# A change to a kernel

A Trainium2 kernel in Tile. Each change is traced through the code before it is run; then its result is given, and at the end why.

## The inputs

From the reference program:

~~~python
D_MODEL = 1024
BATCH = 1
SEQ = 256
DEPTH = 2
DEC_BATCH = 1
DEC_SEQ = 1024
PAST_LEN = 256
GRID_W = 64
N_EVEN = (DEPTH + 1) // 2
N_ODD = DEPTH // 2
EPS = 1e-6
ROPE_BASE = 10000.0
NEG_INF = -1e30
Q_BLOCK = 128
A_HEADS = 16
A_KV_HEADS = 4
A_HEAD_DIM = 64
A_WIDTH = A_HEADS * A_HEAD_DIM
A_KV_WIDTH = A_KV_HEADS * A_HEAD_DIM
WINDOW = 128
BLOCK = 128
B_HEADS = 4
B_HEAD_DIM = 256
B_WIDTH = B_HEADS * B_HEAD_DIM
B_CHUNK = 64
B_CONV = 3
C_HEADS = 16
C_NOPE = 64
C_ROPE = 32
C_VDIM = 64
C_Q_RANK = 384
C_KV_RANK = 256
C_WIDTH = C_HEADS * C_VDIM
AB_SIZES = [A_WIDTH, A_KV_WIDTH, A_KV_WIDTH, A_WIDTH, B_WIDTH, B_WIDTH, B_WIDTH, B_WIDTH, B_WIDTH, 4 * B_HEADS]
AB_IN = sum(AB_SIZES)
AB_SPLITS = [sum(AB_SIZES[:i + 1]) for i in range(len(AB_SIZES) - 1)]
C_SIZES = [C_Q_RANK, C_KV_RANK, C_ROPE, C_WIDTH]
C_IN = sum(C_SIZES)
C_SPLITS = [sum(C_SIZES[:i + 1]) for i in range(len(C_SIZES) - 1)]
kernel_name = "hybrid_dit_swa_mlstm_mla_step"
F32 = jnp.float32
~~~

The reference program's inputs, by name, type and shape:

~~~text
x_prompt: float32 [1, 256, 1024]
x_sample: float32 [1, 1024, 1024]
cache_a_k: float32 [1, 1, 256, 4, 64]
cache_a_v: float32 [1, 1, 256, 4, 64]
state_b_mem: float32 [1, 1, 2, 4, 256, 256]
state_b_norm: float32 [1, 1, 2, 4, 256]
state_b_max: float32 [1, 1, 2, 4]
cache_c_kv: float32 [1, 1, 256, 256]
cache_c_krope: float32 [1, 1, 256, 32]
c: float32 [1, 1024]
c_ctx: float32 [1024]
norm_g: float32 [2, 1024]
w_mod: float32 [2, 1024, 3072]
b_mod: float32 [2, 3072]
w_in_ab: float32 [1, 1024, 7696]
sink_a: float32 [1, 16]
conv_b: float32 [1, 3, 2048]
gate_bias_b: float32 [1, 16]
norm_b: float32 [1, 1024]
w_out_ab: float32 [1, 2048, 1024]
w_in_c: float32 [1, 1024, 1696]
q_norm_c: float32 [1, 384]
w_qb_c: float32 [1, 384, 1536]
kv_norm_c: float32 [1, 256]
w_kvb_c: float32 [1, 256, 2048]
w_out_c: float32 [1, 1024, 1024]
final_norm: float32 [1024]
~~~

## The kernel

This version passes the check below. Parts that the changes do not touch are left out, as marked.

~~~python
# ... lines 1 to 4 stand in the diff
import concourse.bass as bass
import concourse.tile as tile
from concourse import mybir
F32 = mybir.dt.float32
F32R = mybir.dt.float32r
BF16 = mybir.dt.bfloat16
AF = mybir.ActivationFunctionType
ALU = mybir.AluOpType
AX = mybir.AxisListType
PSUM = bass.MemoryType.PSUM
DRAM = bass.MemoryType.DRAM
D = 1024
TS = 1024
TP = 256
T = TS + TP
PAST = 256
NT = T // 128
KD = D // 128
EPS = 1e-6
# ... lines 24 to 65 left out
class Kern:
    def __init__(self, tc, I, O, dbg):
        self.tc, self.nc, self.I, self.O, self.dbg = tc, tc.nc, I, O, dbg
        self.uid = 0
    def nm(self, s):
        self.uid += 1
        return f"{s}_{self.uid}"
    def mm(self, out, lhsT, rhs, start, stop):
        return self.nc.tensor.matmul(out, lhsT, rhs, start=start, stop=stop)
    def tr(self, out, in_):
        p = in_.shape[0]
        self.nc.tensor.transpose(out, in_, self.ident[:p, :p])
    def t(self, pool, shape, dt, tag, bufs=None):
        return pool.tile(shape, dt, tag=tag, name=self.nm(tag), **({"bufs": bufs} if bufs else {}))
    def set_psum(self, **banks):
        for p in getattr(self, "psum", {}).values():
            p.release()
        self.psum = {k: self.tc.alloc_tile_pool(name=self.nm("ps" + k), bufs=n, space=PSUM, reuse_waits="tile")
                     for k, n in banks.items()}
        for p in reversed(list(self.psum)):
            self.psum[p] = self.psum.pop(p)
    def bank(self, k):
        return self.t(self.psum[k], [128, 512], F32, k)
    def ps(self):
        return self.bank("mm" if "mm" in self.psum else "S")
    def psS(self):
        return self.bank("S")
    def psT(self):
        return self.bank("T")
    def psV(self):
        return self.bank("V")
    def dma(self, out, in_):
        f = lambda a: a.bitcast(F32) if a.dtype == F32R else a
        self.nc.sync.dma_start(f(out), f(in_))
    def dma_act(self, out, in_):
        self.nc.scalar.dma_start(out, in_)
def body(tc, I, O, dbg=None, stop_at=None):
    K = Kern(tc, I, O, dbg)
    with ExitStack() as ctx:
        K.const = ctx.enter_context(tc.tile_pool(name="const", bufs=1))
        K.dram = ctx.enter_context(tc.tile_pool(name="dram", bufs=1, space=DRAM))
        K.left = lambda n: tc.alloc_tile_pool(name=n, bufs=1, side="left", reuse_waits="tile")
        K.right = lambda n: tc.alloc_tile_pool(name=n, bufs=1, side="right", reuse_waits="tile")
        K.set_psum(S=6, T=2)
        setup_consts(K)
# ... lines 111 to 123 stand in the diff
    nc, c = K.nc, K.const
    small = c.tile([128, 6, 128], F32, tag="small", name="small")
    K.dma(small, K.I["k_small"].rearrange("p (a f) -> p a f", a=6))
    K.small = small
    K.ident = small[:, 0, :]
    K.mbf = c.tile([128, 3, 128], BF16, tag="mbf", name="mbf")
    nc.vector.tensor_copy(K.mbf[:, 0, :], small[:, 0, :])
    nc.vector.tensor_copy(K.mbf[:, 1:3, :], small[:, 4:6, :])
    K.vpad = c.tile([128, 2, 2], F32, tag="vpad", name="vpad")
    nc.vector.memset(K.vpad, 0.0)
    nc.vector.memset(K.vpad[:, 0, 0:1], 1.0)
    K.mhalf = c.tile([128, 1], F32, tag="mhalf", name="mhalf")
    nc.vector.memset(K.mhalf, -0.5)
def setup_cond(K, sp):
    nc, c = K.nc, K.const
    K.condT = c.tile([128, 16], F32, tag="condT", name="condT")
    crow = sp.tile([16, 128], F32, tag="crow", name="crow")
    cth = sp.tile([16, 128], F32, tag="cth", name="cth")
# ... lines 142 to 144 left out
    nc.vector.scalar_tensor_tensor(crow, cth, 1.0, crow, ALU.add, ALU.mult)
    ps = K.ps()
    K.tr(ps[:, 0:16], crow)
    nc.vector.tensor_copy(K.condT, ps[:, 0:16])
    K.cond4 = c.tile([128, KD, 4], F32R, tag="cond4", name="cond4")
    cv = K.condT.rearrange("p (c k) -> p k c", c=2)
    nc.vector.tensor_copy(K.cond4[:, :, 0:2], cv)
    nc.vector.tensor_sub(K.cond4[:, :, 2:4], cv, K.cond4[:, :, 0:2].bitcast(F32))
    grow = sp.tile([16, 128], F32, tag="grow", name="grow")
    K.dma(grow, K.I["norm_g"].rearrange("l (k p) -> (l k) p", p=128))
    K.gcol = c.tile([128, 16], F32, tag="gcol", name="gcol")
# ... lines 156 to 181 stand in the diff
    B = c.tile([128, 2, 8], F32, tag=f"B{l}", name=f"B{l}")
    for cd in range(2):
        nc.vector.tensor_copy(B[:, cd, :], mv[:, cd, 0, :])
        nc.vector.scalar_tensor_tensor(A[:, cd, :], mv[:, cd, 1, :], 1.0, K.gcol[:, l * 8:(l + 1) * 8],
                                       ALU.add, ALU.mult)
    K.A[l], K.Bm[l] = A, B
class ModBlock:
    def __init__(self, K, l, f0):
        self.K, self.l, self.f = K, l, slice(f0, f0 + 128)
    def load(self, depth):
        K = self.K
        self.w = load_w(K, K.mp, K.I["w_mod"][self.l], [(self.f.start, 128)], 2 * depth, 128, "m", 4, depth)
        self.bm = K.t(K.mp, [4, 128], F32, "bmod", depth)
        K.nc.vector.memset(self.bm, 0.0)
        K.dma(self.bm[0:2], K.I["b_mod"][self.l:self.l + 1, self.f].to_broadcast([2, 128]))
    def run(self):
        K, bm, w = self.K, self.bm, self.w
        ps = K.ps()
        for k in range(KD):
            for i in range(2):
                K.mm(ps[0:4, 0:128], K.cond4[:, k, :], w[k][i], k + i == 0, k + i == KD)
        K.nc.vector.scalar_tensor_tensor(bm, ps[0:4, 0:128], 0.5, bm, ALU.mult, ALU.add)
        K.dma(K.modd[self.l][:, self.f], bm)
class DenseBlock:
    def __init__(self, K, wp, cols, fn, *size, src="w_in_ab"):
        self.K, self.wp, self.cols, self.fn, self.size, self.src, self.w = K, wp, cols, fn, size, src, None
    def load(self):
        if self.w is None:
# ... lines 210 to 215 stand in the diff
    def ask(self, depth):
        while self.mods and len(self.asked) < depth:
# ... lines 218 to 224 stand in the diff
            if step:
                self.ask(depth)
            if self.blocks:
                self.blocks[0].load()
            for cost in b.run():
                self.t += cost
                if step and self.asked and self.t >= step:
# ... lines 232 to 237 stand in the diff
            self.ask(depth)
def mod_cols(K, l, sp):
    nc = K.nc
    rows = K.t(sp, [64, 128], F32, "modrow", 1)
    for a in range(4):
        K.dma(rows[a * 16:(a + 1) * 16, :], K.modd[l][a, 0:2 * D].rearrange("(k p) -> k p", p=128))
    ps = K.psT()
    K.tr(ps[:, 0:64], rows)
    mc = K.t(sp, [128, 64], F32, "modc", 1)
    nc.vector.tensor_copy(mc, ps[:, 0:64])
    nc.vector.tensor_add(mc[:, 0:32], mc[:, 0:32], mc[:, 32:64])
    mod_ab(K, l, mc[:, 0:32].rearrange("p (c a k) -> p c a k", c=2, a=2))
def gate_sum(K, l, sp):
    g = K.t(sp, [16, 2, 128], F32, "gsum", 1)
    for cd in range(2):
        for i in range(2):
            K.dma(g[cd * 8:cd * 8 + 8, i, :], K.modd[l][2 * i + cd, 2 * D:3 * D].rearrange("(k p) -> k p", p=128))
    K.nc.vector.tensor_add(g[:, 0, :], g[:, 0, :], g[:, 1, :])
    K.dma(K.gs[l], g[:, 0, :])
def gate_rows(K, p, l):
    return [gate_row(K, p, l, cd, f"gate{cd}") for cd in range(2)]
def gate_row(K, p, l, cd, tag="gate"):
    t = K.t(p, [128, D], F32, tag, 1)
    K.dma(t, K.gs[l][cd * 8:cd * 8 + 8, :].rearrange("k p -> (k p)").unsqueeze(0).to_broadcast([128, D]))
    return t
def rstd_of(K, pool, ss, n, eps, tag):
    nc = K.nc
    w = ss.shape[1]
    r = K.t(pool, [128, w], F32, tag, 4)
    nc.vector.tensor_scalar(r, ss, 1.0 / n, eps, ALU.mult, ALU.add)
    nc.gpsimd.tensor_tensor(r, r, K.mhalf.to_broadcast([128, w]), ALU.pow)
    return r
def hT_chunk(K, l, ci, xs_tiles, tmp_pool):
    nc = K.nc
    tok0, N = CHUNKS[ci]
    cd = 0 if ci < 2 else 1
    A, B = K.A[l], K.Bm[l]
    for k in range(KD):
        ps = K.psT()
        for i, xs in enumerate(xs_tiles):
            K.tr(ps[:, i * 128:(i + 1) * 128], xs[:, k * 128:(k + 1) * 128])
        t = K.t(tmp_pool, [128, 512], F32, "hT_t", 2)
        nc.vector.tensor_scalar(t[:, 0:N], ps[:, 0:N], A[:, cd, k:k + 1], B[:, cd, k:k + 1], ALU.mult, ALU.add)
        hh = K.hTh[ci][:, k, :]
        hl = K.hTl[ci][:, k, :]
        nc.scalar.copy(hh, t[:, 0:N])
        (nc.gpsimd if k % 3 == 2 else nc.vector).tensor_sub(hl, t[:, 0:N], hh.bitcast(F32))
def xT_chunk(K, ci, xs_tiles, pool):
    N = CHUNKS[ci][1]
    out = []
    for k in range(KD):
# ... lines 289 to 310 stand in the diff
    ss = K.t(pool, [128, 1], F32, "xss", 4)
    nc.scalar.activation(xs, x, AF.Square, accum_out=ss)
    r = rstd_of(K, pool, ss, D, EPS, "xr")
    nc.vector.tensor_scalar(xs, x, r[:, 0:1], None, ALU.mult)
    return xs
def x_src(K, tt):
    if tt < 8:
        return K.I["x_sample"][0, tt * 128:(tt + 1) * 128, :]
    return K.I["x_prompt"][0, (tt - 8) * 128:(tt - 7) * 128, :]
def chunk_of(tt):
    return (tt // 4, tt % 4) if tt < 8 else (2, tt - 8)
def load_w(K, wp, src, cols, bufs=8, width=256, tag="w", kt=2, fbufs=2):
    nc = K.nc
    F = sum(n for _, n in cols)
    out = []
    for a in range(0, KD, kt):
# ... lines 327 to 333 left out
        nc.scalar.copy(wh, wf)
# ... lines 335 to 337 left out
def proj_T(K, w, fs, ci, M=128):
    N = CHUNKS[ci][1]
    ps = K.ps()
    out = ps[0:M, 0:N]
    for k in range(KD):
        wh, wl = w[k]
        h, l = K.hTh[ci][:, k, :], K.hTl[ci][:, k, :]
        a, b = wh[:, fs:fs + M], wl[:, fs:fs + M]
        K.mm(out, a, h, k == 0, False)
        K.mm(out, a, l, False, False)
        K.mm(out, b, h, False, k == KD - 1)
    return ps
def proj_N(K, w, fs, F, tt):
    ci, i = chunk_of(tt)
    s = slice(i * 128, (i + 1) * 128)
    ps = K.ps()
    out = ps[:, 0:F]
    for k in range(KD):
        wh, wl = w[k]
        h, l = K.hTh[ci][:, k, s], K.hTl[ci][:, k, s]
        a, b = wh[:, fs:fs + F], wl[:, fs:fs + F]
        K.mm(out, h, a, k == 0, False)
        K.mm(out, h, b, False, False)
        K.mm(out, l, a, False, k == KD - 1)
# ... lines 362 to 364 left out
def rope(K, pool, ps, P, tok0, N, tab, rot, eng=None):
# ... lines 366 to 373 left out
def split_out(K, pool, src, P, N, scale, dh, dl, eng=None):
    nc = K.nc
    src = src[0:P, 0:N]
    h = K.t(pool, [128, 512], F32R, "so_h", 2)[0:P, 0:N]
    l = K.t(pool, [128, 512], F32R, "so_l", 2)[0:P, 0:N]
    if scale is None:
        nc.scalar.copy(h, src)
        (eng or nc.vector).tensor_sub(l, src, h.bitcast(F32))
    else:
        nc.scalar.mul(h, src, scale)
        nc.vector.scalar_tensor_tensor(l, src, scale, h.bitcast(F32), ALU.mult, ALU.subtract)
    K.dma(dh, h)
    K.dma(dl, l)
def vsplit_out(K, pool, src, ng, dst):
# ... lines 388 to 390 left out
    nc.scalar.copy(t[:, :, 0, :], s)
    nc.vector.tensor_sub(t[:, :, 1, :], s, t[:, :, 0, :].bitcast(F32))
    K.dma(dst, t)
def silu2_out(K, pool, ps, N, dst, tag="sz_th"):
# ... lines 395 to 397 left out
    nc.vector.scalar_tensor_tensor(th, th, 1.0, ps[:, 0:N], ALU.add, ALU.mult)
    K.dma(dst, th if len(dst.shape) == 2 else th.rearrange("p (c t) -> p c t", t=128))
def layer_ab(K):
    nc, I = K.nc, K.I
# ... lines 402 to 405 left out
    d["kh"], d["kl"] = [[dram([128, 1536], F32R, f"k{s}{j}") for j in range(2)] for s in "hl"]
    d["qh"], d["ql"] = [[dram([256, T], F32R, f"q{s}{g}") for g in range(4)] for s in "hl"]
    d["sza"] = [dram([256, T], F32, f"sza{g}") for g in range(4)]
    d["aT"] = [dram([KD, 128, 128], F32, f"aT{t}") for t in range(NT)]
    d["bT"] = [dram([KD, 128, 128], F32, f"bT{t}") for t in range(NT)]
    d["in"] = [dram([NT, 128, 1028], F32, f"in{h}") for h in range(4)]
    d["st"] = [dram([NT, 128, 1024], F32, f"st{h}") for h in range(4)]
    d["sd"] = [dram([NT, 128, 256], F32R, f"sd{h}") for h in range(4)]
    d["g"] = dram([4, NT, 2, 3, 128], F32, "grow")
    K.hTh, K.hTl = [], []
    hp = right("hT0")
    for ci, (t0, N) in enumerate(CHUNKS):
        K.hTh.append(hp.tile([128, KD, N], F32R, tag=f"hh{ci}", name=f"hTh{ci}"))
        K.hTl.append(hp.tile([128, KD, N], F32R, tag=f"hl{ci}", name=f"hTl{ci}"))
    wp = K.wp = right("w0")
    sp = left("start")
    setup_cond(K, sp)
# ... lines 423 to 443 stand in the diff
    for h in range(4):
        blocks += b_proj(K, wp, tp, h)
    mp = K.mp = left("mod")
    K.tp = gtp = left("gtmp")
    dense.run(1, 5.2, 2)
    gates(K, gp, gtp, gt)
    dense.run(5, 5.2, 2)
    dense.finish(2)
    gtp.release()
    mp.release()
# ... lines 454 to 469 stand in the diff
    K.dma(rtab, I["k_ropea"].rearrange("p (a t) -> p a t", a=2))
# ... lines 471 to 488 stand in the diff
    p = right("wo1")
# ... lines 490 to 510 stand in the diff
        K.hTh.append(hp.tile([128, KD, N], F32R, tag=f"hh{ci}", name=f"h1Th{ci}"))
        K.hTl.append(hp.tile([128, KD, N], F32R, tag=f"hl{ci}", name=f"h1Tl{ci}"))
    wp = K.w1 = right("w1")
    sp = right("cst")
    K.cblocks = c_blocks(K)
# ... lines 516 to 522 stand in the diff
        if i == CHUNKS[ci][1] // 128 - 1:
            hT_chunk(K, 1, ci, xst, sp)
            xst = []
    sp.release()
    p.release()
def load_wout(K, p, src, ks):
    nc = K.nc
    stage = [K.t(p, [128, D], F32, "o_y", 2) for _ in range(2)]
    out = [[p.tile([128, D], F32R, tag=f"{t}{i}", name=K.nm(t)) for t in ("woh", "wol")] for i in range(len(ks))]
    for i, (k, (wh, wl)) in enumerate(zip(ks, out)):
        wf = stage.pop(0) if stage else K.t(p, [128, D], F32, "o_y", 2)
        K.dma(wf, src[k * 128:(k + 1) * 128, :])
# ... lines 535 to 543 stand in the diff
    for src in srcs:
        n = sum(src[i + 2] - src[i + 1] for i in range(0, len(src), 3))
        a = K.t(p, [128, nk, 128], F32, "o_a", 2)[:, 0:n, :]
        o = 0
        for i in range(0, len(src), 3):
            m = src[i + 2] - src[i + 1]
            K.dma(a[:, o:o + m, :], src[i][src[i + 1]:src[i + 2]].rearrange("k p t -> p k t"))
            o += m
        ah = K.t(p, [128, nk, 128], F32R, "o_ah", 2)[:, 0:n, :]
        al = K.t(p, [128, nk, 128], F32R, "o_al", 2)[:, 0:n, :]
        nc.scalar.copy(ah, a)
        nc.vector.tensor_sub(al, a, ah.bitcast(F32))
        parts += [(ah[:, k, :], al[:, k, :]) for k in range(n)]
    last = len(parts) - 1
    for n in range(2):
        sl = slice(n * 512, (n + 1) * 512)
        ps = K.ps()
        for i, ((ah, al), (wh, wl)) in enumerate(zip(parts, wt)):
            K.mm(ps, ah, wh[:, sl], i == 0, False)
# ... lines 563 to 569 stand in the diff
    for tt in range(NT):
        ps = proj_N(K, wt, 0, 272, tt)
        blk = tt if tt < 8 else tt + 2
        vsplit_out(K, tp, ps[:, 0:256], 4, d["vhl"][blk])
        nc.vector.tensor_copy(gt[:, tt, :], ps[:, 256:272])
        if tt >= 8:
            v = K.t(tp, [128, 512], F32, "rp_s", 2)[:, 0:256]
            nc.vector.tensor_copy(v, ps[:, 0:256])
            K.dma(K.O["new_cache_a_v"][0, 0, (tt - 8) * 128:(tt - 7) * 128].rearrange("t g d -> t (g d)"), v)
        yield 3
# ... lines 580 to 583 left out
def a_keys(K, wt):
    nc, I, d, tp, rtab = K.nc, K.I, K.d, K.tp, K.rtab
    for j in range(2):
        for ci, (t0, N) in enumerate(CHUNKS):
            ps = proj_T(K, wt, j * 128, ci)
# ... lines 589 to 591 left out
            else:
# ... lines 593 to 595 left out
                pt = K.psT()
                for a in range(2):
                    K.tr(pt[:, a * 128:(a + 1) * 128], kr[:, a * 128:(a + 1) * 128])
                ko = K.t(tp, [128, 512], F32, "rp_s", 2)[:, 0:256].rearrange("p (a f) -> p a f", a=2)
                nc.vector.tensor_copy(ko, pt[:, 0:256].rearrange("p (a f) -> p a f", a=2))
                K.dma(
                    K.O["new_cache_a_k"][0, 0, :, 2 * j:2 * j + 2, :].rearrange("(a p) g d -> p a (g d)", p=128), ko)
            yield 5
        ck = K.t(tp, [128, 512], F32, "rp_s", 2)[:, 0:256].rearrange("p (a f) -> p a f", a=2)
        K.dma(ck, I["cache_a_k"][0, 0, :, 2 * j:2 * j + 2, :].rearrange("(a p) g d -> p a (g d)", p=128))
        pt = K.psT()
        for a in range(2):
            K.tr(pt[:, a * 128:(a + 1) * 128], ck[:, a, :])
        split_out(K, tp, pt[:, 0:256], 128, 256, 0.125, d["kh"][j][:, 1024:1280], d["kl"][j][:, 1024:1280])
def a_sinks(K, ap):
    nc = K.nc
    K.sink = ap.tile([128, 16], F32, tag="sink", name="sink")
    K.dma(K.sink, K.I["sink_a"].to_broadcast([128, 16]))
def a_proj(K, wp, g):
    d = K.d
    def q(wt):
        for ci, (t0, N) in enumerate(CHUNKS):
            for j in range(2):
                ps = proj_T(K, wt, j * 128, ci)
# ... lines 620 to 622 left out
                yield 5
    def z(wt):
        for ci, (t0, N) in enumerate(CHUNKS):
            for j in range(2):
                ps = proj_T(K, wt, j * 128, ci)
                silu2_out(K, K.tp, ps, N, d["sza"][g][j * 128:(j + 1) * 128, t0:t0 + N], "rp_s")
                yield 5
    return [DenseBlock(K, wp, [(o + g * 256, 256)], f, 6, 272) for o, f in ((O_QA, q), (O_ZA, z))]
def a_attn(K, ap, g):
# ... lines 632 to 634 left out
    for nm in ("kh", "kl"):
# ... lines 636 to 638 left out
        kk.append(t)
# ... lines 640 to 642 left out
    for b in range(NT):
        ts_ = slice(b * 128, (b + 1) * 128)
        qs = K.t(ap, [128, 4, 128], F32R, "att_q", 2)
        for half, nm in enumerate(("qh", "ql")):
# ... lines 647 to 660 left out
        for pr in range(2):
            P = K.t(ap, [128, 2, 648], F32, "att_p", 6)
            PP.append(P)
            nm = K.t(ap, [128, 2], F32, "att_nm", 4)
            den = K.t(ap, [128, 2], F32, "att_den", 4)
            for hi in range(2):
# ... lines 667 to 680 left out
                nc.scalar.activation(P[:, hi, off - 128:641], S[:, off:769], AF.Exp, bias=nm[:, hi:hi + 1],
                                     accum_out=den[:, hi:hi + 1])
# ... lines 683 to 692 left out
        for hh in range(4):
# ... lines 694 to 708 left out
def gates(K, pp, gp, gt):
    nc, I = K.nc, K.I
# ... lines 711 to 717 left out
    s = gp.tile([128, NT, 2, 4], F32, tag="gs", name="gs")
# ... lines 719 to 744 left out
    for src, dst in ((GI, LI), (GF, LF)):
# ... lines 746 to 756 left out
    B = gp.tile([36, T], F32, tag="gB", name="gB")
# ... lines 758 to 764 left out
        for rows, rev in ((f, False), (b, True)):
# ... lines 766 to 769 left out
    O = K.O["new_state_b_max"]
# ... lines 771 to 807 left out
    for dr in range(2):
# ... lines 809 to 812 left out
    K.w0 = pp.tile([128, 2, 4, NT], F32, tag="w0b", name="w0b")
# ... lines 814 to 816 left out
    K.cols = []
    for nm, src in (("cv", v), ("cws", ws), ("cem", M)):
        col = pp.tile([128, NT, 36], F32, tag=nm, name=nm)
        ps = K.psT()
# ... lines 821 to 826 left out
    K.cw = pp.tile([128, 3, 16], F32, tag="cw", name="cw")
    ps = K.psT()
# ... lines 829 to 834 left out
    K.nb = pp.tile([128, 8], F32, tag="nb", name="nb")
    ps = K.psT()
# ... lines 837 to 863 left out
        for tt in range(NT):
# ... lines 865 to 872 left out
        for tt in range(NT):
# ... lines 874 to 879 left out
        for ci, (t0, N) in enumerate(CHUNKS):
# ... lines 881 to 887 left out
def mlstm(K, bp, h):
    nc, I, d = K.nc, K.I, K.d
    cv, cws, cem = K.cols
    st, kept = {}, {}
    def new_state(dr, sample):
        C = K.t(bp, [128, 2, 258], F32, "C", 4)
# ... lines 894 to 913 left out
    def step(c, dr, sample, first, last, other, turn=False):
# ... lines 915 to 922 left out
        K.dma(g[:, i:], d["g"][h, c, dr, i:].unsqueeze(0).to_broadcast([128, 3 - i, 128]))
        kT, qT = [X[:, o:o + 256].bitcast(F32).rearrange("p (j t) -> p j t", j=2) for o in (0, 256)]
        vh, vl = X[:, 512:770], X[:, 770:1028]
        if other:
            sf = K.t(bp, [128, 512], F32, "st", 3)
            sd = K.t(bp, [128, 2, 2, 128], F32R, "sd", 2)
            prep(c, dr, kT, qT, g[:, 0:2, :], sf[:, 0:256], sd)
            sh, sl = sd[:, 1, 0, :], sd[:, 1, 1, :]
# ... lines 931 to 934 left out
        else:
            sz = K.t(bp, [128, 512], F32, "stz", 2)
            if not turn:
                sf = K.t(bp, [128, 512], F32, "st", 3)
                K.dma(sf, d["st"][h][c][:, 0:512])
                sd = K.t(bp, [128, 2, 128], F32R, "sdr", 2)
                K.dma(sd, d["sd"][h][c].rearrange("p (a f) -> p a f", a=2))
            K.dma(sz, d["st"][h][c][:, 512:1024])
            sh, sl = sd[:, 0, :], sd[:, 1, :]
        col = 32 * dr + h
        H = K.psS()
        out = H[:, 0:258]
        K.mm(out, sh, vh, True, False)
        K.mm(out, sh, vl, False, False)
        zero = first and not sample
        K.mm(out, sl, vh, False, zero)
        key = (dr, sample)
        if first:
            st[key] = new_state(dr, sample)
        C = st[key]
        if not zero:
            qw = K.t(bp, [128, 2, 128], F32, "qw", 2)
            nc.gpsimd.tensor_mul(qw, qT, g[:, 2, :].unsqueeze(1).to_broadcast([128, 2, 128]))
            qh = K.t(bp, [128, 2, 128], F32R, "qh", 2)
            ql = K.t(bp, [128, 2, 128], F32R, "ql", 2)
            nc.scalar.copy(qh, qw)
# ... lines 961 to 963 left out
            nc.scalar.copy(Ch, C)
            nc.vector.tensor_sub(Cl, C, Ch.bitcast(F32))
            for j in range(2):
                K.mm(out, qh[:, j, :], Ch[:, j, :], False, False)
                K.mm(out, qh[:, j, :], Cl[:, j, :], False, False)
                K.mm(out, ql[:, j, :], Ch[:, j, :], False, j == 1)
        if not (sample and last):
# ... lines 971 to 973 left out
            nc.scalar.mul(kh, km, ws)
            nc.vector.scalar_tensor_tensor(kl, km, ws, kh.bitcast(F32), ALU.mult, ALU.subtract)
            dC = [K.psS() for _ in range(2)]
            for j in range(2):
                o = dC[j][:, 0:258]
                K.mm(o, kh[:, j * 128:(j + 1) * 128], vh, True, False)
                K.mm(o, kh[:, j * 128:(j + 1) * 128], vl, False, False)
                K.mm(o, kl[:, j * 128:(j + 1) * 128], vh, False, True)
            for j in range(2):
                if zero:
                    nc.vector.tensor_copy(C[:, j, :], dC[j][:, 0:258])
                else:
                    nc.vector.scalar_tensor_tensor(C[:, j, :], C[:, j, :], K.w0[:, dr, h, c:c + 1], dC[j][:, 0:258],
                                                   ALU.mult, ALU.add)
        r = K.t(bp, [128, 1], F32, "hr", 4)
        nc.vector.tensor_scalar(r, out[:, 256:257], -1.0, cem[:, c, col:col + 1], ALU.mult, ALU.max)
        nc.vector.tensor_max(r, out[:, 256:257], r)
        nc.vector.reciprocal(r, r)
        if other:
            nc.scalar.activation(sf[:, 256:512], out[:, 0:256], AF.Copy, scale=r[:, 0:1])
            if not turn:
                K.dma(d["st"][h][c][:, 0:512], sf)
            return
        tho, sz = sz[:, 0:256], sz[:, 256:512].rearrange("p (j t) -> p j t", j=2)
        hh = K.t(bp, [128, 256], F32, "hh", 2)
        nc.vector.scalar_tensor_tensor(hh, out[:, 0:256], r[:, 0:1], sf[:, 256:512], ALU.mult, ALU.add)
        nc.vector.scalar_tensor_tensor(hh, tho, 1.0, hh, ALU.add, ALU.mult)
        ss = K.t(bp, [128, 1], F32, "hss", 4)
        nc.scalar.activation(tho, hh, AF.Square, accum_out=ss)
        rs = rstd_of(K, bp, ss, 256, 4 * EPS, "hrs")
        nc.scalar.mul(hh, hh, rs[:, 0:1])
        pt = K.psT()
        for j in range(2):
            K.tr(pt[:, j * 128:(j + 1) * 128], hh[:, j * 128:(j + 1) * 128])
        for j in range(2):
            nc.vector.scalar_tensor_tensor(sz[:, j, :], pt[:, j * 128:(j + 1) * 128],
                                           K.nb[:, 2 * h + j:2 * h + j + 1], sz[:, j, :], ALU.mult, ALU.mult)
        K.dma(d["bT"][c][2 * h:2 * h + 2].rearrange("j p t -> p j t"), sz)
# ... lines 1012 to 1033 stand in the diff
        self.first, self.second = mlstm(K, bp, h)
QSC = float((64 + 32) ** -0.5)
def c_blocks(K):
    d = K.dc = {}
    dram = lambda shape, dt, n: K.t(K.dram, shape, dt, n)
    d["qr"] = [[dram([128, T], F32R, f"cqr{s}{j}") for j in range(4)] for s in range(2)]
    d["kr"] = [dram([32, 1536], F32R, f"ckr{s}") for s in range(2)]
    d["sz"] = [dram([128, T], F32, f"csz{j}") for j in range(8)]
    d["aT"] = [dram([KD, 128, 256], F32, f"caT{c}") for c in range(5)]
    def z_block(z, wt):
        for ci, (t0, N) in enumerate(CHUNKS):
            for j in range(2):
                ps = proj_T(K, wt, j * 128, ci)
                silu2_out(K, K.w1, ps, N, d["sz"][2 * z + j][:, t0:t0 + N])
                yield 5
    def u_block(b, wt):
        for ci, (t0, N) in enumerate(CHUNKS):
            for i in range(N // 128):
                tt = t0 // 128 + i
                ps = proj_N(K, wt, 0, 336, tt)
                K.nc.scalar.copy(K.u[tt][:, b * 336:b * 336 + 336], ps[:, 0:336])
                if b:
                    u_norm(K, tt)
                yield 4
# ... lines 1058 to 1060 left out
    z = [block(672 + 256 * i, 256, partial(z_block, i)) for i in range(4)]
    u = [block(336 * i, 336, partial(u_block, i)) for i in range(2)]
    return [z[0]] + u + z[1:]
def u_norm(K, tt):
    nc, u, p = K.nc, K.u[tt], K.cu
    ss = K.t(p, [128, 2], F32, "uss", 3)
    jk = K.t(p, [128, 384], F32, "ujk", 1)
    nc.scalar.activation(jk, u[:, 0:384], AF.Square, accum_out=ss[:, 0:1])
    nc.scalar.activation(jk[:, 0:256], u[:, 384:640], AF.Square, accum_out=ss[:, 1:2])
    r = K.t(p, [128, 2], F32, "ur", 3)
    nc.vector.tensor_scalar(r[:, 0:1], ss[:, 0:1], 1.0 / 384, EPS, ALU.mult, ALU.add)
    nc.vector.tensor_scalar(r[:, 1:2], ss[:, 1:2], 1.0 / 256, EPS, ALU.mult, ALU.add)
    nc.gpsimd.tensor_tensor(r, r, K.mhalf.to_broadcast([128, 2]), ALU.pow)
    nc.vector.tensor_scalar(u[:, 0:384], u[:, 0:384], r[:, 0:1], None, ALU.mult)
    nc.vector.tensor_scalar(u[:, 384:640], u[:, 384:640], r[:, 1:2], None, ALU.mult)
    if tt >= 8:
        rows = slice((tt - 8) * 128, (tt - 7) * 128)
        K.dma(K.O["new_cache_c_krope"][0, 0, rows, :], u[:, 640:672])
        cko = K.t(p, [128, 256], F32, "cko", 1)
        nc.vector.tensor_mul(cko, u[:, 384:640], K.kvb)
        K.dma(K.O["new_cache_c_kv"][0, 0, rows, :], cko)
def k_rope(K, ci):
    t0, N = CHUNKS[ci] if ci < 3 else (0, 256)
    pt = K.psT()
    for i in range(N // 128):
        K.tr(pt[0:32, i * 128:(i + 1) * 128], K.cc[:, i, 256:288] if ci == 3 else K.u[t0 // 128 + i][:, 640:672])
    src = rope(K, K.cu, pt, 32, t0, N, K.rtab, ROT8) if ci < 2 else pt
    o = (0, 512, 1280, 1024)[ci]
    split_out(K, K.cu, src[0:32, 0:N], 32, N, None, *[K.dc["kr"][s][:, o:o + N] for s in range(2)])
def split_sb(K, src, h, l, scale=None):
    nc = K.nc
    if scale is None:
        nc.scalar.copy(h, src)
        nc.vector.tensor_sub(l, src, h.bitcast(F32))
    else:
        nc.scalar.mul(h, src, scale)
        nc.vector.scalar_tensor_tensor(l, src, scale, h.bitcast(F32), ALU.mult, ALU.subtract)
def layer_c(K):
    nc, I, d = K.nc, K.I, K.dc
# ... lines 1100 to 1104 left out
    K.kvb = cu.tile([128, 256], F32, tag="kvb", name="kvb")
    K.dma(K.kvb, I["kv_norm_c"].to_broadcast([128, 256]))
    K.rtab = cu.tile([128, 2, TS], F32, tag="rtabc", name="rtabc")
    K.cc = cu.tile([128, 2, 288], F32, tag="cc", name="cc")
    K.u = [cu.tile([128, 672], F32, tag=f"u{t}", name=f"u{t}") for t in range(NT)]
    dense = Dense(K.cblocks, [])
    dense.run(1)
# ... lines 1112 to 1115 left out
    ps = K.psT()
    K.tr(ps[:, 0:5], qnr)
    nc.vector.tensor_scalar(ncol[:, 0:3], ps[:, 0:3], QSC, None, ALU.mult)
    nc.vector.tensor_copy(ncol[:, 3:5], ps[:, 3:5])
    dense.run(2)
# ... lines 1121 to 1123 left out
    dense.run(3)
# ... lines 1125 to 1127 left out
    cq = [[lp.tile([128, 3, N], F32R, tag=f"cq{s}{c}", name=f"cq{s}{c}") for c, (_, N) in enumerate(CHUNKS)]
# ... lines 1129 to 1132 left out
    C = Mla(K, wp, cq, ckv)
    C.add_set(sets[0])
    C.weights_v(0)
    C.weights(0)
    sp = left("cqr")
    wr = [sp.tile([128, 3, 512], F32R, tag=f"wr{s}", name=f"wr{s}") for s in range(2)]
    for k in range(3):
        v = [t[:, k, :].rearrange("p (h c) -> p h c", h=16) for t in wr]
        nc.scalar.copy(v[0], wq[:, k, :, 64:96])
        nc.gpsimd.tensor_sub(v[1], wq[:, k, :, 64:96], v[0].bitcast(F32))
    for ci, (t0, N) in enumerate(CHUNKS):
        for k in (0, 1, 2, 3, 4):
            pt = K.psT()
            for i in range(N // 128):
                K.tr(pt[:, i * 128:(i + 1) * 128], K.u[t0 // 128 + i][:, k * 128:(k + 1) * 128])
            if k < 3:
                dst = [t[ci][:, k, :] for t in cq]
            else:
                o = 256 if ci == 2 else 0
                dst = [t[ci][:, k - 3, o:o + N] for t in ckv]
            split_sb(K, pt[:, 0:N], *dst, scale=ncol[:, k:k + 1])
        if ci == 2:
            for k in range(2):
                pt = K.psT()
                for i in range(2):
                    K.tr(pt[:, i * 128:(i + 1) * 128], K.cc[:, i, k * 128:(k + 1) * 128])
                split_sb(K, pt[:, 0:256], *[t[2][:, k, 0:256] for t in ckv])
        for q in range(4):
            ps = K.ps()
            C.products(ps[:, 0:N], [t[:, :, q * 128:(q + 1) * 128] for t in wr], [t[ci] for t in cq], 3)
# ... lines 1163 to 1165 left out
    sp.release()
    cu.release()
    ap = C.ap = left("catt")
    C.add_queries(ap)
    C.add_values(ap, sets[1])
    for c in range(3):
        C.keys(0, c)
    C.queries(0, 0)
    for c in range(3):
        for i in range(2):
            C.values(0, c, i)
    C.add_set(ap)
    K.set_psum(S=3, T=3, V=1, mm=1)
    for p in range(7):
        C.pair(p, C.fill(p))
    fin = {}
    def start_fin():
        for pool in (sets[1], sets[0], wp, lp):
            pool.release()
        p = fin["p"] = right("fin")
        fin["w"] = load_wout(K, p, I["w_out_c"][0], range(KD))
        fin["fn"] = p.tile([128, D], F32, tag="fn", name="fn")
        K.dma(fin["fn"], I["final_norm"].unsqueeze(0).to_broadcast([128, D]))
    def out(tt):
        p = fin["p"]
# ... lines 1191 to 1206 stand in the diff
    K.ps = K.psS
    for tt in range(4, NT):
        out(tt)
    fin["p"].release()
    ap.release()
class Mla:
    SLOTS = ((3, 4, 5), (0, 1, 2), (3, 5, 0), (4, 6, 1), (0, 2, 4), (3, 5, 1), (4, 6, 3), (0, 2, 1))
    def __init__(self, K, wp, cq, ckv):
        self.K, self.wp, self.cq, self.ckv = K, wp, cq, ckv
        self.w, self.KV, self.Q, self.queue = {}, [], [], []
        self.wv = {}
        self.use, self.ahead, self.tail = self.uses(), 0, None
    def add_set(self, pool):
        K, kr, n = self.K, self.K.dc["kr"], len(self.KV)
# ... lines 1221 to 1226 left out
        self.KV.append(keys)
    def add_values(self, *pools):
# ... lines 1229 to 1233 left out
        self.V = {(p, c): tiles[i] for p, row in enumerate(self.SLOTS) for c, i in enumerate(row)}
    def add_queries(self, pool):
        K = self.K
        for c, (_, N) in enumerate(CHUNKS):
            t = [[pool.tile([128, N], F32R, tag=f"cQ{c}{par}{s}", name=f"cQ{c}{par}{s}") for s in range(2)]
                 for par in range(2)]
            for s in range(2):
                K.nc.scalar.mul(t[1][s][0:32, :], K.small.rearrange("p a f -> p (a f)")[0:32, 0:N], 0.0)
            self.Q.append(t)
    def weights(self, p):
        K, wp, nc = self.K, self.wp, self.K.nc
# ... lines 1245 to 1248 left out
        q = [K.t(wp, [128, 3, 2, 64], F32R, f"wq{s}", 1) for s in "hl"]
        nc.scalar.copy(q[0], wq[:, :, :, 0:64])
        nc.gpsimd.tensor_sub(q[1], wq[:, :, :, 0:64], q[0].bitcast(F32))
        kk = [K.t(wp, [128, 2, 2, 64], F32R, f"wk{s}", 1) for s in "hl"]
        nc.scalar.copy(kk[0], wk[:, :, :, 0])
        nc.gpsimd.tensor_sub(kk[1], wk[:, :, :, 0], kk[0].bitcast(F32))
        self.w[p] = [[t.rearrange("p k h c -> p k (h c)") for t in w] for w in (q, kk)]
    def weights_v(self, q):
        K, wp, nc = self.K, self.wp, self.K.nc
        vv = [K.t(wp, [128, 2, 4, 64], F32R, f"wv{s}", 1) for s in "hl"]
        for i in range(2):
# ... lines 1260 to 1263 left out
            nc.scalar.copy(h, wk[:, :, :, 1])
            nc.gpsimd.tensor_sub(l, wk[:, :, :, 1], h.bitcast(F32))
        self.wv[q] = [t.rearrange("p k h c -> p k (h c)") for t in vv]
    def products(self, out, st, mv, kt):
        for k in range(kt):
            for i, (a, b) in enumerate(((0, 0), (0, 1), (1, 0))):
                self.K.mm(out, st[a][:, k, :], mv[b][:, k, :], k + i == 0, k == kt - 1 and i == 2)
    def spread(self, ps, dst, cols):
        for par in range(2):
            r = slice(par * 64, par * 64 + 64)
            split_sb(self.K, ps[r], *[t[r, cols] for t in dst[par]])
    def keys(self, p, c):
        ps = self.K.ps()
        self.products(ps, self.w[p][1], [t[c] for t in self.ckv], 2)
        self.spread(ps, self.KV[p % 2], slice(c * 512, (c + 1) * 512))
    def values(self, q, c, i):
        K = self.K
        ps = K.ps()
        for j in range(2):
            s = slice((2 * i + j) * 128, (2 * i + j + 1) * 128)
            self.products(ps[:, j * 256:(j + 1) * 256], [t[c][:, :, s] for t in self.ckv], self.wv[q], 2)
        src = ps.rearrange("p (j g h d) -> p j g h d", j=2, g=2, h=2)
# ... lines 1286 to 1288 left out
    def queries(self, p, ci):
        K, (t0, N) = self.K, CHUNKS[ci]
        ps = K.ps()
        self.products(ps[:, 0:N], self.w[p][0], [t[ci] for t in self.cq], 3)
        self.spread(ps[:, 0:N], self.Q[ci], slice(0, N))
# ... lines 1294 to 1297 left out
    def fill(self, p):
        q = (p + 1) // 2
        f = [(0, partial(self.queries, p, 1)), (2, partial(self.queries, p, 2)), (4, partial(self.weights, p + 1))]
# ... lines 1301 to 1309 left out
        for _ in self.scores(p):
# ... lines 1311 to 1325 left out
    def scores(self, p):
        K, nc, ap, keys = self.K, self.K.nc, self.ap, self.KV[p % 2]
        for t0, par in ((t0, par) for t0 in range(0, T, 256) for par in range(2)):
            sample = t0 < TS
            ci = t0 // 512
            rows = slice(0, 128 if par else 96)
# ... lines 1332 to 1343 left out
            def finish(b):
                st = K.t(ap, [128, 8], F32, "cst", 4)
                nm, wt, dw, rd = st[:, 0:1], st[:, 1:4], st[:, 4:7], st[:, 7:8]
# ... lines 1347 to 1368 left out
            def one(b, c):
# ... lines 1370 to 1373 left out
                nc.scalar.activation(P[b, c], S, AF.Exp, bias=mx[:, b, c:c + 1],
                                     accum_out=den[:, b, c:c + 1])
# ... lines 1376 to 1393 left out
    def uses(self):
        K, nc = self.K, self.K.nc
        pending = None
        o = sz = None
        while True:
# ... lines 1399 to 1407 left out
            kb0, nk = (0, 10) if t0 < TS else (10, 2)
            av = K.psV()
            for i in range(0, nk, 2):
# ... lines 1411 to 1422 left out
                def pending(i=i, ph=ph, pl=pl, av=av, p=p, par=par, t0=t0, kb0=kb0, nk=nk, o=o, sz=sz):
                    for k in range(2):
                        sl = slice(k * 256, (k + 1) * 256)
# ... lines 1426 to 1445 left out
def kernel(**inputs):
# ... lines 1447 to 1449 left out
    arrays, I, O = {}, {}, {}
    feeds = {n: np.ascontiguousarray(inputs[n]) for n in _INS}
    feeds.update(_constants())
    for n, a in feeds.items():
        arrays[f"in_{n}"] = a
        I[n] = nc.dram_tensor(f"in_{n}", a.shape, mybir.dt.from_np(a.dtype), kind="ExternalInput").ap()
    for n, shape in _OUTS:
        O[n] = nc.dram_tensor(f"out_{n}", shape, F32, kind="ExternalOutput").ap()
# ... lines 1458 to 1461 left out
~~~

## The check

Each version is built for the chip and then run in the instruction-level simulator with its race detector on. The run must end, and the outputs must be finite and agree with the reference within bounds. A version can fail by a data race, a semaphore race, a deadlock, NaN or inf, wrong values, a read of memory that it has not written, or a refusal by the build. The simulator fills memory that was never written with NaN and refuses most reads of bytes that still belong to an earlier tile. Tile gives a tile its slot at its first write; tiles of one tag take their slots in the order in which the code first writes them, while other ready work may be reordered; a deadlock over slots is found when the kernel is built.

## Change 1, to the kernel above

~~~diff
--- before.py
+++ after.py
@@ -1,4 +1,4 @@
-import math
+import itertools
 from contextlib import ExitStack
 from functools import partial
 import numpy as np
@@ -111,13 +111,14 @@
         layer_ab(K)
         layer_c(K)
         K.set_psum()
-def pipelined(gens, ahead=1):
+def pipelined(gens, ahead):
     waiting = []
     for g in gens:
         for use in g:
             waiting.append(use)
             if len(waiting) > ahead:
                 waiting.pop(0)()
+            yield
     for use in waiting:
         use()
 def setup_consts(K):
@@ -156,26 +157,35 @@
     ps = K.ps()
     K.tr(ps[:, 0:16], grow)
     nc.vector.tensor_copy(K.gcol, ps[:, 0:16])
+    brow = sp.tile([16, 128], F32, tag="brow", name="brow")
+    K.dma(brow, K.I["b_mod"][0, 0:2 * D].rearrange("(k p) -> k p", p=128))
+    K.bcol = sp.tile([128, 16], F32, tag="bcol", name="bcol")
+    ps = K.ps()
+    K.tr(ps[:, 0:16], brow)
+    nc.vector.tensor_copy(K.bcol[:, 0:8], ps[:, 0:8])
+    nc.vector.tensor_scalar(K.bcol[:, 8:16], ps[:, 8:16], 1.0, None, ALU.add)
     K.modd = [K.t(K.dram, [4, 3 * D], F32, f"modd{l}") for l in range(2)]
     K.gs = [K.t(K.dram, [16, 128], F32, f"gs{l}") for l in range(2)]
     K.A = [None, None]
     K.Bm = [None, None]
-def mod_start(K, wpool, wbufs):
-    nc, l, blk = K.nc, 0, 256
+def mod_start(K, pool, k):
+    nc, l, c = K.nc, 0, K.const
+    if k == 0:
+        K.A[l], K.Bm[l] = [c.tile([128, 2, 8], F32, tag=f"{n}{l}", name=f"{n}{l}") for n in "AB"]
+    ps = K.ps()
+    for i in range(2):
+        w = K.t(pool, [128, KD, 128], F32, "wm", 3)
+        f = slice(i * D + k * 128, i * D + (k + 1) * 128)
+        K.dma(w, K.I["w_mod"][l, :, f].rearrange("(k p) f -> p k f", p=128))
+        for j in range(KD):
+            K.mm(ps[0:2, i * 128:(i + 1) * 128], K.condT[:, j:16:8], w[:, j, :], j == 0, j == KD - 1)
+    rows = K.t(pool, [2, 256], F32, "mrow", 3)
+    nc.scalar.mul(rows, ps[0:2, 0:256], 0.5)
     pc = K.ps()
-    for f0 in range(0, 2 * D, blk):
-        w = K.t(wpool, [128, KD, blk], F32, "wm", wbufs)
-        K.dma(w, K.I["w_mod"][l, :, f0:f0 + blk].rearrange("(k p) f -> p k f", p=128))
-        ps = K.ps()
-        for k in range(KD):
-            K.mm(ps[0:2, 0:blk], K.condT[:, k:16:8], w[:, k, :], k == 0, k == KD - 1)
-        bm = K.t(wpool, [2, blk], F32, "bmod", 2)
-        K.dma(bm, K.I["b_mod"][l:l + 1, f0:f0 + blk].to_broadcast([2, blk]))
-        nc.vector.scalar_tensor_tensor(bm, ps[0:2, 0:blk], 0.5, bm, ALU.mult, ALU.add)
-        for i in range(blk // 128):
-            k = f0 // 128 + i
-            K.tr(pc[:, 2 * k:2 * k + 2], bm[:, i * 128:(i + 1) * 128])
-    mod_ab(K, l, pc[:, 0:32].rearrange("p (a k c) -> p c a k", a=2, k=KD))
+    for i in range(2):
+        K.tr(pc[:, 2 * i:2 * i + 2], rows[:, i * 128:(i + 1) * 128])
+    nc.vector.tensor_scalar(K.Bm[l][:, :, k], pc[:, 0:2], K.bcol[:, k:k + 1], None, ALU.add)
+    nc.vector.tensor_scalar(K.A[l][:, :, k], pc[:, 2:4], K.bcol[:, 8 + k:9 + k], K.gcol[:, k:k + 1], ALU.add, ALU.mult)
 def mod_ab(K, l, mv):
     nc, c = K.nc, K.const
     A = c.tile([128, 2, 8], F32, tag=f"A{l}", name=f"A{l}")
@@ -210,6 +220,14 @@
             self.w = load_w(self.K, self.wp, self.K.I[self.src][0], self.cols, *self.size)
     def run(self):
         yield from self.fn(self.w)
+def weave(main, n, side, total, lag=0):
+    spent = 0
+    for i in range(n):
+        next(main, None)
+        while spent * n < (i + 1 - lag) * total:
+            spent += next(side, total)
+    for _ in side:
+        pass
 class Dense:
     def __init__(self, blocks, mods):
         self.blocks, self.mods, self.asked, self.t = blocks, mods, [], 0
@@ -218,7 +236,10 @@
             m = self.mods.pop(0)
             m.load(depth)
             self.asked.append(m)
-    def run(self, n, step=0, depth=1):
+    def run(self, *args):
+        for _ in self.stream(*args):
+            pass
+    def stream(self, n, step=0, depth=1):
         for _ in range(n):
             b = self.blocks.pop(0)
             b.load()
@@ -232,6 +253,7 @@
                     self.asked.pop(0).run()
                     self.ask(depth)
                     self.t = max(0, self.t - step)
+                yield cost
     def finish(self, depth):
         while self.asked:
             self.asked.pop(0).run()
@@ -289,22 +311,20 @@
         ps = K.psT()
         for i, xs in enumerate(xs_tiles):
             K.tr(ps[:, i * 128:(i + 1) * 128], xs[:, k * 128:(k + 1) * 128])
-        t = K.t(pool, [128, 512], F32, "hT_t", 10)[:, 0:N]
+        t = K.t(pool, [128, N], F32, f"xT{ci}", 8)
         if k % 2:
             K.nc.vector.tensor_copy(t, ps[:, 0:N])
         else:
             K.nc.scalar.copy(t, ps[:, 0:N])
         out.append(t)
     return out
-def xT_mod(K, l, ci, xT):
+def xT_mod(K, l, ci, k, t):
     nc = K.nc
     cd = 0 if ci < 2 else 1
-    A, B = K.A[l], K.Bm[l]
-    for k, t in enumerate(xT):
-        hh, hl = K.hTh[ci][:, k, :], K.hTl[ci][:, k, :]
-        nc.vector.tensor_scalar(t, t, A[:, cd, k:k + 1], B[:, cd, k:k + 1], ALU.mult, ALU.add)
-        nc.scalar.copy(hh, t)
-        (nc.gpsimd if k % 3 == 2 else nc.vector).tensor_sub(hl, t, hh.bitcast(F32))
+    hh, hl = K.hTh[ci][:, k, :], K.hTl[ci][:, k, :]
+    nc.vector.tensor_scalar(t, t, K.A[l][:, cd, k:k + 1], K.Bm[l][:, cd, k:k + 1], ALU.mult, ALU.add)
+    nc.scalar.copy(hh, t)
+    (nc.gpsimd if (k + ci) % 2 else nc.vector).tensor_sub(hl, t, hh.bitcast(F32))
 def norm_x(K, pool, x, bufs=5):
     nc = K.nc
     xs = K.t(pool, [128, D], F32, "xs", bufs)
@@ -423,21 +443,32 @@
     def load_x(ci):
         xs = []
         for tt in range(CHUNKS[ci][0] // 128, (CHUNKS[ci][0] + CHUNKS[ci][1]) // 128):
-            x = K.t(sp, [128, D], F32, "xin", 3)
+            x = K.t(sp, [128, D], F32, "xin", 8)
             K.dma(x, x_src(K, tt))
-            xs.append(norm_x(K, sp, x, 6))
+            ss = K.t(sp, [128, 1], F32, "xss", 4)
+            jk = K.t(sp, [128, D], BF16, "xjk", 1)
+            nc.scalar.activation(jk, x, AF.Square, accum_out=ss)
+            r = rstd_of(K, sp, ss, D, EPS, "xr")
+            nc.vector.tensor_scalar(x, x, r[:, 0:1], None, ALU.mult)
+            xs.append(x)
         return xs
-    xT = xT_chunk(K, 0, load_x(0), sp)
-    mod_start(K, sp, 3)
-    xT_mod(K, 0, 0, xT)
+    xT = []
     gt = K.const.tile([128, NT, 16], F32, tag="gt", name="gt")
     mods = [ModBlock(K, 0, 2 * D + f) for f in range(0, D, 128)]
     mods += [ModBlock(K, 1, f) for f in range(0, 3 * D, 128)]
     blocks = [DenseBlock(K, wp, [(O_VA, 256), (O_G, 16)], partial(a_values, K, gt), 6, 272)]
     dense = Dense(blocks, mods)
-    blocks[0].load()
-    for ci in (1, 2):
-        xT_mod(K, 0, ci, xT_chunk(K, ci, load_x(ci), sp))
+    todo = []
+    for k in range(3):
+        xT.append(xT_chunk(K, k, load_x(k), sp))
+    for k in range(KD):
+        mod_start(K, sp, k)
+        todo += [(ci, k) for ci in range(len(xT))]
+        for ci, j in todo:
+            xT_mod(K, 0, ci, j, xT[ci][j])
+        todo = []
+        if k == 3:
+            blocks[0].load()
     sp.release()
     gp = left("gates")
     tp = right("bproj")
@@ -454,16 +485,13 @@
     K.set_psum(S=3, mm=2, V=1, T=2)
     bp = left("mls")
     ml = [Mlstm(K, bp, h) for h in range(4)]
-    for h in range(4):
-        ml[h].first()
+    for h in range(3):
+        weave(ml[h].first(), 10, dense.stream(3), 90)
         if h == 0:
             mod_cols(K, 1, bp)
             for l in range(2):
                 gate_sum(K, l, bp)
-        if h < 3:
-            dense.run(3)
-            ml[h].second()
-            dense.run(2)
+        weave(ml[h].second(), 10, dense.stream(2), 60)
     tp.release()
     tp = K.tp = right("aproj")
     rtab = K.rtab = tp.tile([128, 2, TS], F32, tag="rtab", name="rtab")
@@ -471,18 +499,14 @@
     blocks.append(DenseBlock(K, wp, [(O_KA, 256)], partial(a_keys, K), 6, 272))
     for g in range(4):
         blocks += a_proj(K, wp, g)
-    dense.run(2)
-    ml[3].second()
-    dense.run(1)
+    weave(ml[3].first(), 10, dense.stream(2), 60)
+    weave(ml[3].second(), 10, dense.stream(2), 2*30)
     bp.release()
     K.set_psum(D=2, mm=1, V=1, T=2)
     ap = left("att")
     a_sinks(K, ap)
-    attn = lambda *gs: pipelined([a_attn(K, ap, g) for g in gs], 2)
-    attn(0)
-    dense.run(3)
-    attn(1)
-    dense.run(3)
+    attn = pipelined([a_attn(K, ap, g) for g in range(4)], 2)
+    weave(attn, 2 * NT, dense.stream(5), 150, 1)
     tp.release()
     wp.release()
     hp.release()
@@ -490,21 +514,26 @@
     w = I["w_out_ab"][0]
     ks = [8, 9, 10, 11, 12, 13, 14, 15, 0, 1, 2, 3]
     wt = load_wout(K, p, w, ks)
-    attn(2, 3)
     K.y1 = [K.t(K.dram, [128, D], F32, f"y1_{t}") for t in range(NT)]
     K.y2 = [K.t(K.dram, [128, D], F32, f"y2_{t}") for t in range(NT)]
     gate = gate_rows(K, p, 0)
-    for tt in range(NT):
-        srcs = [(d["bT"][tt], 0, 6), (d["bT"][tt], 6, 8, d["aT"][tt], 0, 4)]
-        y = out_tile(K, p, srcs, wt, gate[0 if tt < 8 else 1], x_src(K, tt), 6)
-        K.dma(K.y1[tt], y)
+    def first_part(tts):
+        for tt in tts:
+            srcs = [(d["bT"][tt], 0, 6), (d["bT"][tt], 6, 8, d["aT"][tt], 0, 4)]
+            K.dma(K.y1[tt], out_tile(K, p, srcs, wt, gate[0 if tt < 8 else 1], x_src(K, tt), 6))
+            yield 1
+    weave(attn, 2 * NT + 1, first_part(range(9)), 9, 7)
+    banks = itertools.cycle((partial(K.bank, "mm"), K.psT, K.psT))
+    K.ps = lambda: next(banks)()
+    for _ in first_part(range(9, NT)):
+        pass
     p.release()
     ap.release()
     gp.release()
+    del K.ps
     K.set_psum(S=5, T=3)
     p = left("wo2")
     wt = load_wout(K, p, w, range(4, 8))
-    gate = gate_rows(K, p, 0)
     hp = K.hp1 = right("hT1")
     K.hTh, K.hTl = [], []
     for ci, (t0, N) in enumerate(CHUNKS):
@@ -516,7 +545,9 @@
     K.cblocks[0].load()
     xst = []
     for tt in range(NT):
-        y = out_tile(K, p, [(d["aT"][tt], 4, 8)], wt, gate[0 if tt < 8 else 1], K.y1[tt], 4)
+        if tt in (0, 8):
+            gate = gate_row(K, p, 0, tt // 8)
+        y = out_tile(K, p, [(d["aT"][tt], 4, 8)], wt, gate, K.y1[tt], 4, xb=2)
         K.dma(K.y2[tt], y)
         xst.append(norm_x(K, sp, y, 4))
         ci, i = chunk_of(tt)
@@ -535,9 +566,9 @@
         nc.scalar.copy(wh, wf)
         (nc.gpsimd if i % 3 else nc.vector).tensor_sub(wl, wf, wh.bitcast(F32))
     return out
-def out_tile(K, p, srcs, wt, gate, res, nk):
+def out_tile(K, p, srcs, wt, gate, res, nk, each=None, xb=1, fast=False):
     nc = K.nc
-    x = K.t(p, [128, D], F32, "o_x", 1)
+    x = K.t(p, [128, D], F32, "o_x", xb)
     K.dma(x, res)
     y = K.t(p, [128, D], F32, "o_y", 2)
     parts = []
@@ -563,7 +594,9 @@
             K.mm(ps, ah, wl[:, sl], False, False)
             K.mm(ps, al, wh[:, sl], False, i == last)
         nc.vector.tensor_mul(y[:, sl], ps, gate[:, sl])
-        nc.gpsimd.tensor_add(y[:, sl], y[:, sl], x[:, sl])
+        (nc.vector if fast else nc.gpsimd).tensor_add(y[:, sl], y[:, sl], x[:, sl])
+        if each:
+            each(sl, y, x)
     return y
 def a_values(K, gt, wt):
     nc, I, d, tp = K.nc, K.I, K.d, K.tp
@@ -1012,22 +1045,30 @@
     def first():
         for i in range(4):
             step(i, 0, True, i == 0, False, True, i == 3)
+            yield
             step(7 - i, 1, True, i == 0, False, True, i == 3)
             if i == 1:
+                yield
                 step(8, 0, False, True, False, True)
+                yield
                 step(9, 1, False, True, False, True)
+            yield
     def second():
         for i in range(4, 8):
             step(i, 0, True, False, i == 7, False, i == 4)
+            yield
             step(7 - i, 1, True, False, i == 7, False, i == 4)
             if i == 5:
+                yield
                 step(9, 0, False, False, True, False)
+                yield
                 step(8, 1, False, False, True, False)
-        for dr in range(2):
-            C = st[(dr, False)]
-            K.dma(K.O["new_state_b_mem"][0, 0, dr, h].rearrange("(j p) e -> p j e", p=128), C[:, :, 0:256])
-            K.dma(K.O["new_state_b_norm"][0, 0, dr, h].rearrange("(j p e) -> p j e", p=128, e=1),
-                              C[:, :, 256:257])
+                for dr in range(2):
+                    C = st[(dr, False)]
+                    K.dma(K.O["new_state_b_mem"][0, 0, dr, h].rearrange("(j p) e -> p j e", p=128), C[:, :, 0:256])
+                    K.dma(K.O["new_state_b_norm"][0, 0, dr, h].rearrange("(j p e) -> p j e", p=128, e=1),
+                          C[:, :, 256:257])
+            yield
     return first, second
 class Mlstm:
     def __init__(self, K, bp, h):
@@ -1191,16 +1232,17 @@
         if tt in (0, 8):
             fin["gate"] = gate_row(K, p, 1, tt // 8)
         src = d["aT"][tt // 2][:, :, (tt % 2) * 128:(tt % 2) * 128 + 128]
-        y = out_tile(K, p, [(src, 0, 4), (src, 4, 8)], fin["w"], fin["gate"], K.y2[tt], 4)
-        ss = K.t(p, [128, 1], F32, "fss", 3)
-        sq = K.t(p, [128, D], F32, "o_x", 1)
-        nc.scalar.activation(sq, y, AF.Square, accum_out=ss)
-        r = rstd_of(K, p, ss, D, EPS, "fr")
-        nc.vector.scalar_tensor_tensor(y, y, r[:, 0:1], fin["fn"], ALU.mult, ALU.mult)
-        if tt < 8:
-            K.dma(K.O["y_sample"][0, tt * 128:(tt + 1) * 128, :], y)
-        else:
-            K.dma(K.O["y_prompt"][0, (tt - 8) * 128:(tt - 7) * 128, :], y)
+        dst = K.O["y_sample"][0, tt * 128:(tt + 1) * 128] if tt < 8 else K.O["y_prompt"][0, (tt - 8) * 128:(tt - 7) * 128]
+        ss = K.t(p, [128, 4], F32, "fss", 3)
+        def square(sl, y, x):
+            nc.scalar.activation(x[:, sl], y[:, sl], AF.Square, accum_out=ss[:, sl.start // 512:sl.start // 512 + 1])
+        y = out_tile(K, p, [(src, 0, 4), (src, 4, 8)], fin["w"], fin["gate"], K.y2[tt], 4, square, fast=tt == NT - 1)
+        nc.vector.tensor_add(ss[:, 2:3], ss[:, 0:1], ss[:, 1:2])
+        r = rstd_of(K, p, ss[:, 2:3], D, EPS, "fr")
+        for n in range(0, D, 512):
+            sl = slice(n, n + 512)
+            nc.vector.scalar_tensor_tensor(y[:, sl], y[:, sl], r[:, 0:1], fin["fn"][:, sl], ALU.mult, ALU.mult)
+            K.dma(dst[:, sl], y[:, sl])
     C.pair(7, [(0, partial(C.queries, 7, 1)), (2, partial(C.queries, 7, 2)), (7, start_fin), (24, partial(out, 0)),
                (29, partial(out, 1)), (34, partial(out, 2)), (39, partial(out, 3))])
     C.finish()
~~~

### Trace

1. Hunks in order.
- Import: `math` becomes `itertools`.
- `pipelined` becomes a generator.
- `setup_cond`: new `brow`, `bcol` in `sp`, one `K.ps()` bank.
- `mod_start(k)`: allocates A0/B0; tags `wm` (3), `mrow` (3); two banks per call.
- `weave` is new; `Dense.stream` yields costs.
- `xT_chunk`: tag `xT{ci}`, 8 slots, width N; `xT_mod` works per k.
- `load_x`: `xin` 8 slots, normed in place; `xjk` bf16; new start order; `blocks[0].load()` at k==3.
- mLSTM heads 0..2 woven with dense blocks; head 3 `first()` moves into the `aproj` phase.
- Attention woven with `dense.stream(5)`, then with `first_part`; `K.ps` overridden, then deleted.
- Second output stage: one `gate_row` tag, `o_x` 2 slots.
- `out_tile`: `each`, `xb`, `fast`.
- `first`/`second` yield; state DMAs move to i==5.
- Final `out`: norm and store by halves.

2. Import. Is `math` still used? No printed line uses it; the omitted lines cannot be checked.

3. `mod_start`. `bcol[:,0:8]` is the shift bias, `bcol[:,8:16]` the scale bias plus 1. For k=0, f is 0:128 and 1024:1152; for k=7, 896:1024 and 1920:2048. Two groups share bank `ps`, at columns 0:128 and 128:256. The Trainium skill, PSUM — Partial Sum Buffer, says a first matmul clears written-bits, not data. Group 0 has ended (j==7) before group 1 starts, so its sums stay readable. `pc[:,0:2]` is shift by condition and `pc[:,2:4]` scale by condition. B = 0.5·mm + b and A = (0.5·mm + b + 1)·g, the same formula as old `mod_ab` with a=0 shift, a=1 scale. Both pointer scalars are fp32 in SBUF, with one PSUM input. `A[:,:,k]` is written before `xT_mod(..,k)` reads it.

4. Start slots. `xin` takes 4+4+2 = 10 tiles in 8 slots. Tiles 8 and 9 need tiles 0 and 1, which the chunk 0 transposes free; those come earlier in the code. Each `xT{ci}` has 8 tiles in 8 slots. `wm` is freed by its own matmuls. No cycle forms. `xT_mod` runs for all 3×8 pairs (ci,k).

5. Start space per partition. New `sp`, its large tiles: xin 32 + xjk 2 + xT 16+16+8 + wm 12 + mrow 3 = 89 KiB. Old, its large tiles: xin 12 + xs 24 + hT_t 20 + wm 24 + bmod 2 = 82 KiB. With hT at 80 KiB, the growth in these is 7 KiB. The size of `wp` lies in omitted lines, so the total cannot be formed.

6. `weave` counts. `first()` yields 2,4,2,2 = 10 times, each yield after a step. In `second()`, the tenth yield follows the last step, so n=10 runs everything. With lag 0, i=9 pulls side until spent ≥ total; `next(side, total)` ends the loop once side is exhausted, and `for _ in side` drains the rest. `dense.stream(3)` takes `depth` 1, `step` 0, as `run(3)` did.

7. mLSTM against its projections. Old order per head: `first(h)`, 3 blocks, `second(h)`, 2 blocks, so 15 blocks after the 6 run earlier. With a_values plus 4×5 b_proj, that is 21 = 6+15. Head h+1's five blocks are still complete before `first(h+1)`, and head h's data before `first(h)`. The interleave only moves head h+1 blocks earlier. `mod_cols` now follows the three dense blocks; `modd` was finished by `dense.finish(2)`. `dC` holds 2 of 3 S banks with H, while dense uses `mm`, so the tags are disjoint.

8. Head 3 `first()` now follows `tp.release()`. It reads `d["in"]`, `d["g"]` in DRAM and `K.cols`, `K.w0` in `gp`, all alive. `prep` is left out. Tag `C` has 4 slots. `first()` allocates four states per head, the sample pair at i=0 and the prompt pair at i=1. Every reader of the previous head's states, including the state DMAs, is traced earlier. The DMAs at i==5 follow `step(9,0,...)` and `step(8,1,...)`, the last updates of `st[(dr, False)]`.

9. Attention blocks. The list is K, q0, z0, q1, z1, q2, z2, q3, z3 (9). The two weaves run K, q0, z0, q1, leaving 5. `2*NT` and `2*NT+1` imply one use per block: 40 yields, and the 41st `next` flushes the two waiting uses. The yield inside `a_attn` is left out. In the first weave (n=20, total 150, lag 1), after main step i, spent ≥ 7.5·i. Each block costs 6×5 = 30. z1 is complete when the sixth yield returns, at spent 30, reached after i=4. Head group 1 starts at i=10, with q1 already done and z1 done. Group 2 starts only in the second weave, after the side is drained. No `sza` or `qh` read precedes its write.

10. Second weave: n=21, total 9, lag 7. Does `first_part(tt)` read `aT[tt][0:4]` before groups 0 and 1 wrote it? These k-slices are heads 0..7, two slices per group. After 20 nexts, uses 0..17 have run; uses 18 and 19 (group 1, b=8, 9) run at i=0 and 1. The side starts when 0 < (i−6)·9, at i=7, giving tt=0. At i=9, 21 < 27 gives tt=1; at i=20, 126/21 = 6 tiles; the drain does 6..8. All reads follow. `aT[tt]` slices 4:8 are written around these reads, in disjoint bytes, under dependence tracking.

11. PSUM in this phase: D=2, mm=1, V=1, T=2. `K.ps()` gives `mm` for out_tile, released after `tensor_mul`. The old `dense.run` used `mm` with the same pools, but never with a use pending. Whether `a_attn` holds an `mm` or `T` bank across its yield lies in omitted lines 667–708. After attention the cycle gives mm, T for tile 9, both free. `del K.ps` removes the instance attribute set above, restoring the method.

12. Space in `wo1`. Pools `p` and `ap` were both alive in the old order too, with the same tags. `wo2` trades two gate tiles (8 KiB) for one gate plus a second `o_x`: the same 8 KiB. The gate for tt=8 waits for tile 7's multiplies, which are traced earlier. Old `tp`, `wp`, `hp` are released after the side drains; the pending uses live in `ap`.

13. Final `out`. `square` overwrites `x[:, sl]` after the add has read that half; the other half is untouched until its turn. `ss[:,0]` and `ss[:,1]` are written via index 0//512 and 512//512, and their sum goes to column 2; column 3 is never read. `rstd_of` gets width 1. Each half of `y` is scaled and stored to a [128,512] slice with contiguous rows. The vector add with two SBUF inputs starts both at partition 0.

14. Weighing. No printed line gives a fault. The riskiest new accesses are `first_part` reading `aT[tt][0:4]` while attention is in flight, where in `weave(attn, 2 * NT + 1, first_part(range(9)), 9, 7)` all reads follow the writes, and the growth of the start pool, which cannot be summed. The forecast is a pass.

Verdict before the run: it passes the check (chance of passing: 66 in 100).

### Result

The version passed the check.

## Why change 1 passed

A near version produced NaN or inf:

~~~text
output 0 (1, 256, 1024): relative error 4.860e-06 (under 2e-2 is asked for); farthest at (0, 204, 516): 4.4090094566345215 for 4.41012716293335
output 1 (1, 1024, 1024): relative error 1.549e-05 (under 2e-2 is asked for); farthest at (0, 122, 312): 4.263705253601074 for 4.271036624908447
output 2 (1, 1, 256, 4, 64): relative error 4.515e-07 (under 2e-2 is asked for); farthest at (0, 0, 67, 3, 30): -3.768756628036499 for -3.76875376701355
output 3 (1, 1, 256, 4, 64): relative error 4.548e-07 (under 2e-2 is asked for); farthest at (0, 0, 182, 1, 35): 1.7678977251052856 for 1.767901062965393
[cut]
~~~

From that version to this one:

~~~diff
--- before.py
+++ after.py
@@ -1064,10 +1064,10 @@
                 yield
                 step(8, 1, False, False, True, False)
+                for dr in range(2):
+                    C = st[(dr, False)]
+                    K.dma(K.O["new_state_b_mem"][0, 0, dr, h].rearrange("(j p) e -> p j e", p=128), C[:, :, 0:256])
+                    K.dma(K.O["new_state_b_norm"][0, 0, dr, h].rearrange("(j p e) -> p j e", p=128, e=1),
+                          C[:, :, 256:257])
             yield
-        for dr in range(2):
-            C = st[(dr, False)]
-            K.dma(K.O["new_state_b_mem"][0, 0, dr, h].rearrange("(j p) e -> p j e", p=128), C[:, :, 0:256])
-            K.dma(K.O["new_state_b_norm"][0, 0, dr, h].rearrange("(j p e) -> p j e", p=128, e=1),
-                              C[:, :, 256:257])
     return first, second
 class Mlstm:
~~~

The rule that decides the case comes from the code. `weave` calls `next(main, None)` exactly `n` times and drains only `side` (`for _ in side`). Anything in `main` after its n-th yield is therefore not traced by that call, and each `second()` generator is woven only once.

`second()` yields 2+4+2+2 = 10 times, and every call passes n=10, for example `weave(ml[h].second(), 10, dense.stream(2), 60)`. The tenth `next` stops at the `yield` that ends i=7.

The near version kept the `new_state_b_mem` and `new_state_b_norm` DMAs after the loop, past that yield. No head issued them, so both outputs stayed unwritten, and the simulator fills unwritten memory with NaN. The message is cut after output 3. The four outputs printed are finite and inside the bound, which fits, since none of them depends on those DMAs. The lines for the two state outputs are not printed; the place of these DMAs is the only difference between the two versions.

The same lines also stood after the loop in the original kernel. There `second()` was a plain function and ran to its end.

This version places the DMAs under `if i == 5`, after `step(8, 1, False, False, True, False)` and before the sixth yield. They are traced, and they follow the last updates of `st[(0, False)]` and `st[(1, False)]`. On the chip this version was not run.

The trace in hindsight. Steps 6 and 8 decided it: ten yields against n=10 with nothing after the last yield, and the DMAs placed after the last prompt updates. The trace never asked why the DMAs moved, and step 14 ranked the `aT` reads and the pool growth above the undrained `main`.

Several steps rested on left-out lines: 2 (`math`), 5 (`wp` size), 7 (five blocks per `b_proj`), 8 (`prep`, a read of `d["in"]`), 9 and 10 (one use per block, 40 yields), 11 (banks held across a yield) and 12 (pending uses in `ap`). The pass settles, for the build and the simulator, the import, the space, the slot cycles and the attention count.

To carry over. When a function that issues instructions becomes a generator driven by a fixed number of `next` calls, count its yields against that number. Unless the driver makes one more `next` than there are yields, check that no instruction, an output DMA above all, stands after the last yield that is reached.
